# A change to a kernel

A Trainium2 kernel in Tile. Each change is traced through the code before it is run; then its result is given, and at the end why.

## The inputs

From the reference program:

~~~python
D_MODEL = 1024
BATCH = 1
SEQ = 256
DEPTH = 1
PLE_DIM = 256
HEAD_DIM = 64
D_MIX = D_MODEL
SB_HEADS = D_MIX // 2 // HEAD_DIM
RET_HEADS = D_MIX // 2 // HEAD_DIM
SB_WIDTH = SB_HEADS * HEAD_DIM
RET_WIDTH = RET_HEADS * HEAD_DIM
D_IN = 3 * SB_WIDTH + 4 * RET_WIDTH
Q_BLOCK = 128
RET_CHUNK = 128
ROPE_BASE = 10000.0
N_EXPERTS = 32
TOP_K = 4
D_EXPERT = D_MODEL
SWIGLU_LIMIT = 7.0
SWIGLU_ALPHA = 1.702
MOE_BLOCK = 128
EPS = 1e-6
DEPTH_2 = 2
CHUNK = 64
N_MIXERS = 2
N_LAYERS_A = (DEPTH_2 + 1) // 2
N_LAYERS_B = DEPTH_2 // 2
SGU_BLOCK = 128
SGU_WIDTH = 2 * D_MODEL
SGU_GROUPS = 16
SGU_GROUP_DIM = SGU_WIDTH // SGU_GROUPS
RWKV_HEAD_DIM = 64
RWKV_HEADS = D_MODEL // RWKV_HEAD_DIM
DECAY_LORA = 64
AAA_LORA = 64
MV_LORA = 32
GATE_LORA = 128
FFN_HIDDEN = 4 * D_MODEL
RMS_EPS = 1e-6
LN_EPS = 1e-5
GN_EPS = 64e-5
_drawn_inputs = setup_inputs
def setup_inputs(seed=0):
    out = dict(first_inputs(seed))
    for name, value in second_inputs(seed + 1).items():
        if name != "x":
            out[name + "_2"] = value
    return out
def setup_inputs(seed=0):
    import zlib
    import numpy as np
    out = dict(_drawn_inputs(seed))
    spreads = {}
    factors = {'sb_q_gain': 3.634,
     'sb_k_gain': 2.885,
     'b_up_gate': 5.627,
     'b_down': 6.476,
     'g_ple_norm': 8.0,
     'sgu_b_in_2': 6.988,
     'sgu_ln_g_2': 5.258,
     'sgu_ln_b_2': 8.0,
     'rwkv_w_lora_a_2': 8.0,
     'rwkv_w_lora_b_2': 8.0,
     'rwkv_a0_2': 7.311,
     'rwkv_k_k_2': 29.043,
     'rwkv_k_a_2': 5.419,
     'rwkv_ln_g_2': 6.317,
     'rwkv_ln_b_2': 28.106}
    for name, (base, spread) in spreads.items():
        noise = np.random.default_rng([zlib.crc32(name.encode()), seed]).standard_normal(out[name].shape)
        drawn = base * np.exp(spread * noise) if base else spread * noise
        out[name] = __import__('jax').numpy.asarray(drawn.astype(out[name].dtype))
    for name, factor in factors.items():
        out[name] = (out[name] * factor).astype(out[name].dtype)
    return out
~~~

## The kernel

This version passes the check below. Parts that the changes do not touch are left out, as marked.

~~~python
from contextlib import ExitStack
from itertools import chain
import numpy as np
import concourse.bass as bass
import concourse.tile as tile
from concourse import mybir
F32 = mybir.dt.float32
F32R = mybir.dt.float32r
BF16 = mybir.dt.bfloat16
I32 = mybir.dt.int32
U32 = mybir.dt.uint32
AF = mybir.ActivationFunctionType
ALU = mybir.AluOpType
AX = mybir.AxisListType
S = 256
D = 1024
KD = D // 128
NT = S // 128
EXP = 32
# ... lines 20 to 55 left out
def const_tables():
# ... lines 57 to 63 left out
    e = {
        "lt": lt,
        "sel": p[:, None] % 32 == np.arange(EXP)[None, :],
# ... lines 67 to 93 left out
    out, at = {}, 0
# ... lines 95 to 105 left out
class Net:
    def __init__(self, tc, ctx, a):
        self.tc, self.nc, self.ctx, self.a = tc, tc.nc, ctx, a
        self.const = ctx.enter_context(tc.tile_pool(name="const", bufs=1))
        self.wp = ctx.enter_context(tc.tile_pool(name="wp", bufs=RING))
        self.res = ctx.enter_context(tc.tile_pool(name="res", bufs=1))
        self.small = ctx.enter_context(tc.tile_pool(name="small", bufs=2))
        self.ps = ctx.enter_context(tc.tile_pool(name="ps", bufs=1, space=bass.MemoryType.PSUM))
        self.queue, self.live, self.slots, self.rooms = [], [], [], [[self.wp, RING, RING]]
        self.gp, self.grans, self.half, self.got, self.ahead = None, [], 0, [], None
    def stream(self, pieces):
        self.queue += pieces
        self.pump()
    def pump(self):
        while self.queue:
            if self.queue[0][0] == "end":
                self.live.append((*self.queue.pop(0), None))
                continue
            room = next((r for r in self.rooms if r[1]), None)
# ... lines 125 to 128 left out
            if kind == "slot":
                self.slots.append(t)
# ... lines 131 to 133 left out
            self.live.append((kind, v, room))
# ... lines 135 to 137 left out
    def extend(self, pool, n):
        self.rooms.append([pool, n, n])
# ... lines 140 to 142 left out
    def get(self):
        _, v, room = self.live.pop(0)
        self.got.append(room)
# ... lines 146 to 157 left out
    def split(self, src, pool, tag, bufs, engine=None):
# ... lines 159 to 170 left out
    def fill_one(self, engine=None):
# ... lines 172 to 177 left out
        self.grans.append(self.split(v, self.gp, "g", LOOK + 1, engine))
# ... lines 179 to 188 left out
    def granules(self, ctx, side="right"):
        if self.gp:
            return
        self.gp = ctx.enter_context(self.tc.tile_pool(name="gran", bufs=1, side=side))
# ... lines 193 to 196 left out
        ctx.callback(end)
    def mm3(self, out, stat, mov, first, last):
        mm = self.nc.tensor.matmul
        mm(out, stat[0], mov[0], start=first, stop=False)
        mm(out, stat[0], mov[1], start=False, stop=False)
        mm(out, stat[1], mov[0], start=False, stop=last)
    def bank(self, tag, bufs, shape=(128, 512)):
# ... lines 204 to 227 left out
        at, width = offsets([(name, v.shape[1]) for name, v in const_tables()[n].items()])
# ... lines 229 to 251 left out
        rs = self.small.tile([128, NT], F32, tag="rs", name="rs")
# ... lines 253 to 320 left out
    def chunk_T(self, x, after={}):
# ... lines 322 to 331 left out
    def chunk_W(self, x, finish, after={}):
# ... lines 333 to 346 left out
    def splitter(self, src, pool, bufs=3):
        return lambda k: self.split(src[:, k], pool, "xs", bufs)
# ... lines 349 to 359 left out
    def mixers(self, x, xs, room):
        with ExitStack() as ctx, ExitStack() as early:
            self.granules(ctx, "left")
            mr = ctx.enter_context(self.tc.tile_pool(name="mxr", bufs=1))
            mp = early.enter_context(self.tc.tile_pool(name="mx", bufs=1, side="right"))
            def done():
                early.close()
                self.extend(room.enter_context(self.tc.tile_pool(name="more", bufs=1, side="right")), MORE)
            self._mixers(x, xs, mp, mr, done)
    def rope_tables(self, mp):
        nc = self.nc
        pos_i = mp.tile([128, NT], I32, name="pos_i")
# ... lines 372 to 374 left out
        pos = mp.tile([128, NT], F32, name="pos")
        nc.vector.tensor_copy(pos, pos_i)
        tmp = mp.tile([128, 2, 2, NT, 32], F32, name="ang", tag="kT")
# ... lines 378 to 394 left out
        sc = mp.tile([128, 2, NT, 32], F32, name="sc")
        nc.scalar.activation(out=sc, in_=ang, func=AF.Sin)
        rope = {}
        for nm, gname in (("rq", "rq_gain"), ("rk", "rk_gain")):
            tab = mp.tile([128, 2, NT, 64], F32, name="rope" + nm)
# ... lines 400 to 408 left out
    def _mixers(self, x, xs, mp, mr, done):
# ... lines 410 to 413 left out
        z = mp.tile([128, H, 384], F32, name="z", tag="z")
        sp = mp.tile([128, H, 384], F32, name="sp", tag="sp")
        self.load_tables(1, mp)
        qT = xs.rearrange("p t (a s) -> p (t a) s", s=S).rearrange("p (m h) s -> p m h s", h=2)
        nc.gpsimd.memset(qT, 0.0)
        sbq = mp.tile([128, 1], F32, name="sbq")
# ... lines 420 to 437 left out
        def heads(nm):
            pp = psum[nm]
            raw = mp.tile([128, NT, H, HD], F32, name="raw", tag="raw", bufs=3)
            ss = self.small.tile([128, NT * H], F32, tag="ssh", name="ssh")
            for t in range(NT):
                sq = mp.tile([128, H, HD], F32, name="sq", tag="sq", bufs=3)
# ... lines 444 to 454 left out
            if nm[0] == "r":
                rot = mp.tile([128, NT, H, HD], F32, name="rot", tag="raw", bufs=3)
                tab = [rope[nm][:, i].unsqueeze(2).to_broadcast([128, NT, H, HD]) for i in range(2)]
                for t in range(NT):
                    tmp = mp.tile([128, H, HD], F32, name="tmp", tag="sq", bufs=3)
# ... lines 460 to 469 left out
        def heads_T(nm):
            raw = raws[nm]
            out = T[nm] = qT if nm[1] == "q" else mp.tile([128, 4, S], F32, name="kT", tag="kT")
# ... lines 473 to 486 left out
        def values(nm):
            v = V[nm] = mp.tile([128, NT, 576], F32, name=nm)
# ... lines 489 to 596 left out
        rope.update(self.rope_tables(mp))
        self.together((4, chunk("ak")), (4, heads("aq")))
        self.together((4, chunk("rq")), (6, chain(heads_T("aq"), heads("ak"))))
        self.together((4, chunk("rk")), (12, chain(heads_T("ak"), sb_scores())), (5, heads("rq")))
# ... lines 601 to 603 left out
        rsb = self.spread(rs_x, mp)
        self.together((2, values("rv")))
        self.together((4, gate(rsb)), (8, chain(sb_weights(0), sb_weights(4))))
        nc.scalar.activation(out=rgT, in_=rgT, func=AF.Silu)
        yb = mr.tile([128, NT, H, HD], F32, name="yb")
        scs = mp.tile([128, H, 384], F32, name="scs", tag="sp")
# ... lines 610 to 612 left out
        self.together((4, chain(ret_values(0), ret_values(1))))
        self.together((4, chain(sb_values(0), sb_values(2))), (6, chain(normed(0), normed(1))))
# ... lines 615 to 621 left out
        def finish(t, c, p):
# ... lines 623 to 625 left out
            nc.gpsimd.tensor_copy(xs[:, t, c * 512 : (c + 1) * 512], o)
        self.proj_T(get, KD, finish, then=lambda: self.turn_ahead(x))
    def route(self, x, mp, tp_):
# ... lines 629 to 638 left out
        rs = mp.tile([128, NT], F32, name="mrs")
        nc.vector.tensor_copy(rs, self.factors())
        lg = tp_.tile([128, NT, EXP], F32, name="lg")
        gates = mp.tile([128, NT, EXP], F32, name="gates")
        mask = tp_.tile([128, NT, EXP], F32, name="mask")
        mask16 = tp_.tile([128, NT, EXP], BF16, name="mask16")
        rank = mp.tile([128, NT, EXP], F32, name="rank")
# ... lines 646 to 679 left out
        yield rank, gates, rs
# ... lines 681 to 685 left out
        for t in range(NT):
            nc.vector.tensor_scalar(top[:, t, 0:4], top[:, t, 0:4], sums[:, t : t + 1], None, op0=ALU.mult)
            nc.vector.tensor_tensor(hot[:, t], hot[:, t], top[:, t, 0:4].unsqueeze(2).to_broadcast([128, 4, EXP]), op=ALU.mult)
            nc.vector.tensor_reduce(out=gates[:, t], in_=hot[:, t].rearrange("p j e -> p e j"), axis=AX.X, op=ALU.add)
        most = mp.tile([1, 1], F32, name="most")
        self.most = mp.tile([1, 1], I32, name="most_i")
        nc.vector.tensor_reduce(out=most, in_=p[0:1, 128 : 128 + EXP], axis=AX.X, op=ALU.max)
        nc.vector.tensor_copy(self.most, most)
        yield
    def down_biases(self, x, gates, pool):
        nc = self.nc
        gT = pool.tile([EXP, S], F32, name="gT")
        p = self.tp()
        for t in range(NT):
            nc.tensor.transpose(p[:EXP, t * 128 : (t + 1) * 128], gates[:, t], self.tab("ident"))
        nc.vector.tensor_copy(gT, p[:EXP, :S])
        yield
        for t in range(NT):
            for c in range(2):
                p = self.ms()
                nc.tensor.matmul(p, gT[:, t * 128 : (t + 1) * 128], self.bd[:, c * 512 : (c + 1) * 512], start=True, stop=True)
                o = x[:, t, c * 512 : (c + 1) * 512]
                nc.vector.tensor_tensor(o, o, p, op=ALU.add)
            yield
    def moe_consts(self, res):
        nc, a = self.nc, self.a
        self.load_tables(4, res)
        self.wr = res.tile([128, KD + 3, EXP], F32, name="wr")
        nc.gpsimd.memset(self.wr[:, KD:], 0.0)
        nc.gpsimd.dma_start(out=self.wr[:, :KD], in_=a["w_router"][0].rearrange("(k p) e -> p k e", p=128))
        self.lt16 = res.tile([128, 128], BF16, name="lt16")
        nc.gpsimd.tensor_copy(self.lt16, self.tab("lt"))
        self.ones16 = res.tile([128, 128], BF16, name="ones16")
        nc.gpsimd.memset(self.ones16, 1.0)
        self.sel16 = res.tile([96, EXP], BF16, name="sel16")
        nc.gpsimd.tensor_copy(self.sel16, self.tab("sel")[:96])
    def expert_biases(self, pool):
        nc, a = self.nc, self.a
        self.bu = pool.tile([EXP, 2 * D], F32, name="bu_f")
        nc.gpsimd.dma_start(out=self.bu, in_=a["b_up_gate"][0])
        self.bd = pool.tile([EXP, D], F32, name="bd")
        nc.gpsimd.dma_start(out=self.bd, in_=a["b_down"][0])
    def up_biases(self, pool, tmp):
        nc = self.nc
        self.bu16 = pool.tile([96, 2 * D], BF16, name="bu16")
        h = tmp.tile([EXP, 2 * D], BF16, name="bu_h")
        for j in range(3):
            nc.vector.tensor_copy(h, self.bu)
            nc.vector.tensor_copy(self.bu16[j * 32 : (j + 1) * 32], h)
            if j < 2:
                nc.vector.tensor_tensor(self.bu, self.bu, h, op=ALU.subtract)
    def onehot(self, slots, rs, engine=None):
        o = self.ma.tile([128, NT, 2, CAP], F32, name="oh", tag="oh")
        for i, (rank, e) in enumerate(slots):
            for t in range(NT):
                (engine or self.nc.gpsimd).tensor_scalar(
                    o[:, t, i], self.tab("iota"), rank[:, t, e : e + 1], rs[:, t : t + 1], op0=ALU.is_equal, op1=ALU.mult
                )
        return o.rearrange("p t i s -> p t (i s)")
    def gated_onehot(self, slots, gates, engine=None):
        g = self.ma.tile([128, NT, 2, CAP], F32, name="go", tag="go")
        for i, (rank, e) in enumerate(slots):
            for t in range(NT):
                (engine or self.nc.gpsimd).tensor_scalar(
                    g[:, t, i], self.tab("iota"), rank[:, t, e : e + 1], gates[:, t, e : e + 1], op0=ALU.is_equal, op1=ALU.mult
                )
        return g.rearrange("p t i s -> p t (i s)")
    def gather(self, o, xs, xeT):
        nc = self.nc
        for c in range(2):
            p = self.tp()
            for j in range(4):
                f0 = (4 * c + j) * 128
                for t in range(NT):
                    nc.tensor.matmul(p[:, j * 128 : (j + 1) * 128], xs[:, t, f0 : f0 + 128], o[:, t], start=t == 0, stop=t == NT - 1)
            g = self.col("g_ffn")[:, 4 * c : 4 * c + 4].unsqueeze(2).to_broadcast([128, 4, 128])
            nc.vector.tensor_tensor(xeT[:, 4 * c : 4 * c + 4], p.rearrange("p (j s) -> p j s", j=4), g, op=ALU.mult)
            yield
    def gate_T(self, go, goT):
        nc = self.nc
        p = self.tp()
        for t in range(NT):
            nc.tensor.transpose(p[:, t * 128 : (t + 1) * 128], go[:, t], self.tab("ident"))
        nc.scalar.activation(out=goT, in_=p[:, :S], func=AF.Copy)
# ... lines 770 to 776 stand in the diff
        for k in range(KD):
            w = next(pieces)
            for n, p in enumerate(banks):
                for i in range(2):
                    nc.tensor.matmul(
                        p[i * 64 : i * 64 + 64], xeT[:, k, i * CAP : (i + 1) * CAP], w[i][:, 0, n * 512 : (n + 1) * 512],
                        start=k == 0, stop=False,
                    )
            if k < KD - 1:
# ... lines 786 to 791 stand in the diff
                nc.tensor.matmul(
                    p[i * 64 : i * 64 + 64], sel[i].to_broadcast([96, CAP]), self.bu16[:, n * 512 : (n + 1) * 512], start=False, stop=True
                )
        h = self.mp.tile([128, D], F32, name="h", tag="h")
        for c in range(2):
            g = self.mp.tile([128, 512], F32, name="g", tag="g", bufs=2)
            l = self.mp.tile([128, 512], F32, name="l", tag="l", bufs=2)
            o = h[:, c * 512 : (c + 1) * 512]
            nc.vector.tensor_scalar(g, banks[c], 7.0, None, op0=ALU.min)
            nc.scalar.activation(out=o, in_=g, func=AF.Sigmoid, scale=1.702)
            nc.vector.tensor_scalar(l, banks[2 + c], 7.0, -7.0, op0=ALU.min, op1=ALU.max)
            nc.vector.scalar_tensor_tensor(l, l, 1.0, g, op0=ALU.add, op1=ALU.mult)
            nc.vector.tensor_tensor(o, l, o, op=ALU.mult)
        return h
    def down(self, h, pieces):
        nc = self.nc
        hT = self.mp.tile([128, KD, 128], F32, name="hT", tag="hT")
        for c in range(2):
            p = self.tp()
            for j in range(4):
                nc.tensor.transpose(p[:, j * 128 : (j + 1) * 128], h[:, c * 512 + j * 128 :][:, :128], self.tab("ident"))
            nc.vector.tensor_copy(hT[:, 4 * c : 4 * c + 4].rearrange("p j s -> p (j s)"), p)
        banks = [self.acc() for _ in range(2)]
        for k in range(0, KD, 2):
            w = next(pieces)
            for kk in range(2):
                for c, p in enumerate(banks):
                    for i in range(2):
                        nc.tensor.matmul(
                            p[i * 64 : i * 64 + 64], hT[:, k + kk, i * CAP : (i + 1) * CAP], w[i][:, kk, c * 512 : (c + 1) * 512],
                            start=k + kk == 0, stop=k + kk == KD - 1,
                        )
        next(pieces)
        y = self.mp.tile([128, D], F32, name="y", tag="y")
        for c, p in enumerate(banks):
            nc.scalar.activation(out=y[:, c * 512 : (c + 1) * 512], in_=p, func=AF.Copy)
        return y
    def combine(self, x, y, goT):
        nc = self.nc
        for c in range(2):
            for t in range(NT):
                p = self.ms()
                nc.tensor.matmul(p, goT[:, t * 128 : (t + 1) * 128], y[:, c * 512 : (c + 1) * 512], start=True, stop=True)
                o = x[:, t, c * 512 : (c + 1) * 512]
                nc.vector.tensor_tensor(o, o, p, op=ALU.add)
                yield
    def moe(self, x, xs, room, opened, aside={}):
        nc, tc, a = self.nc, self.tc, self.a
        with ExitStack() as ctx:
            self.extend(room.enter_context(tc.tile_pool(name="rest", bufs=1, side="right")), REST)
            m1 = ctx.enter_context(tc.tile_pool(name="moe1", bufs=1))
            self.ma = ctx.enter_context(tc.tile_pool(name="moea", bufs=1))
            pair = lambda e: [(rank, e), (rank, e + 1)]
            with tc.tile_pool(name="moe0", bufs=1) as m0:
                steps = self.route(x, m1, m0)
                rank, gates, rs = next(steps)
                xeT, goT = self.slot_tiles()
# ... lines 849 to 872 stand in the diff
                    self.overflow(x, xs, rank, gates, rs)
                    (xeT, goT), steps = prepared(e)
                    for _ in steps:
# ... lines 876 to 882 stand in the diff
                    self.withdraw()
                if e == 10:
                    room.close()
                    opened()
                if e in aside:
                    aside[e]()
            for _ in range(3):
                next(more)
            self.turn_ahead(x)
            next(more)
            self.fill()
    def pair_pieces(self):
        for n in range(12):
            yield self.get(), self.get()
            self.free()
            self.free()
            if n in (7, 11):
                yield None
    def overflow(self, x, xs, rank, gates, rs):
        nc, tc, a = self.nc, self.tc, self.a
        most = nc.values_load(self.most, min_val=0, max_val=S)
        with tc.If(most > CAP):
            with tc.tile_pool(name="ovf", bufs=1) as op, tc.For_i(0, EXP, 1) as e:
                re = op.tile([128, NT, 1], F32, name="re")
                ge = op.tile([128, NT, 1], F32, name="ge")
                se = op.tile([96, 1], BF16, name="se")
                nc.gpsimd.dma_start(out=re, in_=rank[:, :, bass.ds(e, 1)], allow_slow_non_contiguous=True)
                nc.gpsimd.dma_start(out=ge, in_=gates[:, :, bass.ds(e, 1)], allow_slow_non_contiguous=True)
                nc.gpsimd.dma_start(out=se, in_=self.sel16[:, bass.ds(e, 1)], allow_slow_non_contiguous=True)
                def pieces():
                    for n in range(12):
                        w = op.tile([128, PIECE], F32, tag="ow", name="ow")
                        src, nk = (a["w_up_gate"], 1) if n < 8 else (a["w_down"], 2)
                        r0 = n % 8 * nk * 128
                        w = w.rearrange("p (k n) -> p k n", k=nk)
                        nc.gpsimd.dma_start(
                            out=w, in_=src[0][bass.ds(e, 1), r0 : r0 + nk * 128].rearrange("a (k p) n -> p (a k) n", p=128)
                        )
                        yield w, w
                        if n in (7, 11):
                            yield None
                for base in range(CAP, S, 2 * CAP):
                    ps = pieces()
                    slots = []
                    for b in (base, base + CAP):
                        r = op.tile([128, NT, 1], F32, name="rb", tag="rb", bufs=2)
                        nc.gpsimd.tensor_scalar(r, re, -float(b), None, op0=ALU.add)
                        slots.append((r, 0))
                    xeT, goT = self.slot_tiles()
                    for _ in chain(self.gather(self.onehot(slots, rs), xs, xeT), self.gate_T(self.gated_onehot(slots, ge), goT)):
                        pass
                    for _ in self.combine(x, self.down(self.up([se, se], xeT, ps), ps), goT):
                        pass
    def ple_ahead(self, pool):
        nc, tc, a = self.nc, self.tc, self.a
        self.pe = pool.tile([128, NT, D], F32, name="pe")
        with tc.tile_pool(name="plea", bufs=1) as pp:
            p = pp.tile([128, NT, 256], F32, name="p")
            nc.gpsimd.dma_start(out=p, in_=a["p"][0, 0].rearrange("(t p) d -> p t d", p=128))
            pt = self.tp()
            for k in range(2):
                for t in range(NT):
                    nc.tensor.transpose(pt[:, (k * NT + t) * 128 :][:, :128], p[:, t, k * 128 : (k + 1) * 128], self.tab("ident"))
            pT = pp.tile([128, 2, S], F32, name="pT")
            nc.vector.tensor_copy(pT.rearrange("p k s -> p (k s)"), pt)
            w = self.get()
            for t in range(NT):
                for c in range(2):
                    b = self.ms()
                    for k in range(2):
                        nc.tensor.matmul(
                            b, pT[:, k, t * 128 : (t + 1) * 128], w[:, k, c * 512 : (c + 1) * 512], start=k == 0, stop=k == 1
                        )
                    nc.vector.tensor_copy(self.pe[:, t, c * 512 : (c + 1) * 512], b)
            self.free()
    def ple(self, x):
        nc, tc, a = self.nc, self.tc, self.a
        with ExitStack() as ctx:
            pp = ctx.enter_context(tc.tile_pool(name="ple", bufs=1))
            self.granules(ctx)
            xT, late = self.to_T3(x, self.col("g_ple"), pp)
            self.fill()
            gate = pp.tile([128, NT, D], F32, name="gate")
            rs, done = None, []
            def finish(t, c, b):
                cs = slice(c * 512, (c + 1) * 512)
                o = gate[:, t, cs]
                nc.scalar.activation(out=o, in_=b, func=AF.Sigmoid, scale=rs[:, t : t + 1])
                nc.vector.tensor_tensor(o, o, self.pe[:, t, cs], op=ALU.mult)
                nc.vector.tensor_tensor(x[:, t, cs], x[:, t, cs], o, op=ALU.add)
                done.append((t, c))
                if len(done) > 1:
                    self.square(x, *done[-2])
            def get(k):
                nonlocal rs
                if k == 1:
                    late()
                if k == 2:
                    self.load_sqrt()
                    self.squares(x)
                    rs = self.factors()
                    self.ssq = self.small.tile([128, NT, 2], F32, tag="ssq", name="ssq")
                return [v[:, k] for v in xT]
            self.proj_T(get, KD, finish)
            self.turn_ahead(x)
            self.square(x, *done[-1])
    def ffn(self, x, gain, then=None):
        nc, tc = self.nc, self.tc
        with ExitStack() as ctx:
            fp = ctx.enter_context(tc.tile_pool(name="ffn", bufs=1))
            self.granules(ctx)
            xT, late = self.to_T3(x, gain, fp)
            self.fill()
            rs = self.factors()
            rs2 = fp.tile([128, NT], F32, name="rs2")
            nc.vector.tensor_tensor(rs2, rs, rs, op=ALU.mult)
            h = fp.tile([128, 32, S], F32, name="h1")
            for n in range(8):
                def finish(m, p):
                    r = fp.tile([128, S], F32, tag="relu", name="relu", bufs=3)
                    nc.scalar.activation(out=r, in_=p, func=AF.Relu)
                    nc.vector.tensor_tensor(h[:, 4 * n + m], r, r, op=ALU.mult)
                self.chunk_W(xT, finish, {} if n else {0: late})
            self.proj_T(self.splitter(h, fp), 32, self.add_to(x, rs2), then=then)
    def sgu_consts(self, res):
        nc, tc, a = self.nc, self.tc, self.a
        self.wsT = res.tile([128, 16, 128], F32, name="wsT")
        self.se = res.tile([128, 16, 128], F32, name="sgu_e")
        with tc.tile_pool(name="sguw", bufs=1) as sp:
            ws = sp.tile([128, 16, 128], F32, name="ws")
            nc.gpsimd.dma_start(out=ws, in_=a["sgu_w_s_2"][0].rearrange("g i j -> i g j"))
            nc.vector.memset(ws[0:64, :, 64:128], 0.0)
            nc.gpsimd.dma_start(out=self.se, in_=a["sgu_b_s_2"][0:1].partition_broadcast(128).rearrange("p a g i -> p (a g) i"))
            for g in range(0, 16, 4):
                p = self.tp()
                for j in range(4):
                    nc.tensor.transpose(p[:, j * 128 : (j + 1) * 128], ws[:, g + j], self.tab("ident"))
                nc.vector.tensor_copy(self.wsT[:, g : g + 4].rearrange("p g i -> p (g i)"), p)
            for g in range(0, 16, 4):
                p = self.ms()
                nc.tensor.matmul(p, self.tab("ones"), self.wsT[:, g : g + 4].rearrange("p g i -> p (g i)"), start=True, stop=True)
                for j in range(4):
                    nc.vector.scalar_tensor_tensor(
                        self.se[:, g + j], p[:, j * 128 : (j + 1) * 128], self.col("sgu_b")[:, g + j : g + j + 1], self.se[:, g + j],
                        op0=ALU.mult, op1=ALU.add,
                    )
    def sgu_bias(self, tile):
        self.vb = tile.rearrange("p t d -> p (t d)").rearrange("p (c n) -> p c n", n=512)
        self.nc.gpsimd.dma_start(
            out=self.vb.rearrange("p c n -> p (c n)"),
            in_=self.a["sgu_b_in_2"][:, 2048:].partition_broadcast(128).rearrange("p a n -> p (a n)"),
        )
    def sgu(self, x):
        nc, tc, a = self.nc, self.tc, self.a
        with ExitStack() as ctx:
            sp = ctx.enter_context(tc.tile_pool(name="sgu", bufs=1))
            self.granules(ctx)
            xT, late = self.to_T3(x, self.col("nmix")[:, 0:8], sp)
            self.fill()
            rs = self.factors()
            u = sp.tile([128, 16, S], F32, name="u")
# ... lines 1044 to 1050 stand in the diff
                    nc.vector.scalar_tensor_tensor(o, p, rs[:, t : t + 1], self.vb[:, c], op0=ALU.mult, op1=ALU.add)
                    nc.scalar.activation(out=o, in_=o, func=AF.Gelu)
                    nc.vector.bn_stats(out=st[:, t, c], in_=o)
            mv = sp.tile([128, NT, 2], F32, name="mv")
            rv = sp.tile([128, NT], F32, name="rv")
            for t in range(NT):
                nc.vector.bn_aggr(out=mv[:, t], in_=st[:, t])
            self.rstd(rv, mv[:, :, 1], 1, 1e-5)
            for t in range(NT):
                for c in range(4):
                    o = v[:, t, c * 512 : (c + 1) * 512]
                    nc.gpsimd.tensor_scalar(o, o, mv[:, t, 0:1], rv[:, t : t + 1], op0=ALU.subtract, op1=ALU.mult)
            for n in range(4):
                def finish(m, p):
                    m += 4 * n
                    z = sp.tile([128, S], F32, tag="gate", name="gate", bufs=3)
                    nc.vector.tensor_tensor(z, p, rsb, op=ALU.mult)
                    nc.scalar.activation(out=u[:, m], in_=z, func=AF.Gelu, bias=self.col("sgu_bu")[:, m : m + 1])
                self.chunk_W(xT, finish)
            def gated(g):
                p = self.ms() if g % 2 else self.tp()
                for t in range(NT):
                    nc.tensor.matmul(p[:, t * 128 : (t + 1) * 128], v[:, t, g * 128 : (g + 1) * 128], self.wsT[:, g], start=True, stop=True)
                s = sp.tile([128, NT, 128], F32, tag="gate", name="gate", bufs=3)
                nc.vector.scalar_tensor_tensor(
                    s, p[:, :S].rearrange("p (t i) -> p t i", t=NT), self.col("sgu_g")[:, g : g + 1],
                    self.se[:, g].unsqueeze(1).to_broadcast([128, NT, 128]), op0=ALU.mult, op1=ALU.add,
                )
                nc.vector.tensor_tensor(u[:, g], u[:, g], s.rearrange("p t i -> p (t i)"), op=ALU.mult)
                return self.split(u[:, g], sp, "xs", 3)
            ahead = [gated(0), gated(1)]
            def get(k):
                if k + 2 < 16:
                    ahead.append(gated(k + 2))
                return ahead.pop(0)
            self.proj_T(get, 16, self.add_to(x), then=lambda: self.turn_ahead(x))
    def rwkv(self, x, gc):
        with ExitStack() as ctx:
            rp = ctx.enter_context(self.tc.tile_pool(name="rk", bufs=1))
            self._rwkv(x, rp, gc, ctx)
        self.give(7)
    def _rwkv(self, x, rp, gc, ctx):
        nc, tc, a = self.nc, self.tc, self.a
        NCH, C, HP = 4, 64, 8
        ident = self.tab("ident")
        small, col = self.small, self.col
        mm = nc.tensor.matmul
        left, right, late = ExitStack(), ExitStack(), ExitStack()
        self.granules(gc)
        self.load_tables(2, rp)
        sel = self.tab("sel64")
        ar = rp.tile([128, 2, HP, S], F32, name="ar")
        kz = rp.tile([128, 34, C], F32, name="kz")
        sg = rp.tile([128, S], F32, name="sg")
        pc = rp.tile([128, HP, NCH], F32, name="pc")
        bon = rp.tile([128, NCH, 8], F32, name="bon")
        bonus = rp.tile([128, HP, 2], F32, name="bonus")
        ka1 = rp.tile([128, HP], F32, name="ka1")
        kk, r = ar[:, 0], ar[:, 1]
        k2 = kz[:, 1:33].rearrange("p (m c) t -> p m (c t)", m=HP)
        tiles = [self.scratch() for _ in range(7)]
        view = lambda t: t.rearrange("p (m s) -> p m s", m=HP)
        kka, pinv, cum = (view(t) for t in tiles[:3])
        xA, xB = ([view(t).bitcast(F32R) for t in tiles[i : i + 2]] for i in (3, 5))
        for b in (0, 33):
            nc.gpsimd.tensor_copy(kz[:, b], sel)
        rm2 = right.enter_context(tc.tile_pool(name="rm2", bufs=1, side="right"))
        rm = left.enter_context(tc.tile_pool(name="rm", bufs=1))
        self.load_tables(3, rm)
        la = rm.tile([128, KD, 128], F32, name="la")
        lam = rm.tile([128, KD, 128], F32, name="lam")
        lb = rm.tile([128, D], F32, name="lb")
        gla = rm.tile([128, KD, 128], F32, name="gla")
        lo = rm.tile([128, 2 * S], F32, name="lo")
        hT = rm.tile([128, KD, S + 1], F32, name="rhT")
        xx = rm.tile([128, KD, S], F32, name="xx")
        xg = rm.tile([128, KD, S], F32, name="xg")
        xm = rm.tile([128, KD, S], F32, name="xm")
        for o, wa, wb in ((0, "rwkv_w_lora_a_2", "rwkv_w_lora_b_2"), (64, "rwkv_a_lora_a_2", "rwkv_a_lora_b_2")):
            nc.sync.dma_start(out=la[:, :, o : o + 64], in_=a[wa][0].rearrange("(k p) n -> p k n", p=128))
# ... lines 1131 to 1134 left out
        rs = self.factors()
        diag = []
        for t in range(NT):
            diag.append(small.tile([128, 128], F32, tag="diag", name="diag"))
# ... lines 1139 to 1246 left out
        right.close()
# ... lines 1248 to 1251 left out
        left.close()
        rb = left.enter_context(tc.tile_pool(name="rb", bufs=1))
# ... lines 1254 to 1330 left out
        rb2 = left.enter_context(tc.tile_pool(name="rb2", bufs=1))
# ... lines 1332 to 1378 left out
        for c in range(NCH):
# ... lines 1380 to 1383 left out
            next(work)
# ... lines 1385 to 1410 left out
        gc.close()
# ... lines 1412 to 1419 left out
        rc = left.enter_context(tc.tile_pool(name="rc", bufs=1))
# ... lines 1421 to 1442 left out
        def maps(c):
# ... lines 1444 to 1460 left out
            def total(g, j0):
# ... lines 1462 to 1464 left out
                for j in range(2):
                    m = 4 * g + j0 + j
                    kt = kz[:, 1 + m * NCH + c]
                    lo, hi = (kt, sel) if g == 0 else (sel, kt)
                    for half in range(1 if last else 2):
                        o = q[:, j * 256 + half * 128 :][:, :128]
                        m1, m2 = (dpc[:, m], bB[:, c, m]) if half else (heads(br, m), heads(be, m))
                        mm(o[0:64], lo, m1, start=True, stop=False)
                        mm(o[64:128], hi, m1, start=True, stop=False)
# ... lines 1474 to 1537 left out
        first, out = maps(0), values_out()
        for _ in range(2):
            next(first)
        for _ in range(4):
            next(first)
            next(out)
        nc.gpsimd.memset(vx[0][64:128, 0], 0.0)
        nc.gpsimd.memset(vx[1][0:64, 0], 0.0)
        self.together((4, first), (2, gated(0)))
# ... lines 1547 to 1553 left out
        before = normed(c - 1)
        self.together((2, before))
        left.close()
        self.granules(gc)
        xp = ctx.enter_context(tc.tile_pool(name="ro", bufs=1))
        xs = [[xp.tile([128, S], F32R, name=f"xs{k}{i}") for i in range(2)] for k in range(KD)]
        def operand(k, t, engine=None):
            ts = slice(t * 128, t * 128 + 128)
            return self.split_to(yT[:, k, ts], *[v[:, ts] for v in xs[k]], engine)
# ... lines 1563 to 1572 left out
        w.append(self.grans.pop(0))
        self.together((4, last[1]))
        def begun(product):
            for t in range(NT):
# ... lines 1577 to 1580 left out
                for k in range(ahead):
                    for n in range(2):
                        product(t, n, k, w[k], xs[k])
        def get(k):
            for t in range(NT):
                operand(k, t)
            return xs[k]
        self.proj_T(get, KD, self.add_to(x), (ahead, begun), lambda: self.turn_ahead(x))
    def together(self, *streams):
        steps = []
        for j, (n, _, *first) in enumerate(streams):
            first = first[0] if first else 0
            steps += [(first + (1 - first) * i / n, j) for i in range(n)]
        for _, j in sorted(steps):
            next(streams[j][1])
# ... lines 1596 to 1600 left out
        rs = self.factors()
# ... lines 1602 to 1620 left out
def raw(pieces):
    return [("raw", ap) for _, ap in pieces]
# ... lines 1623 to 1648 left out
def network(tc, a, out):
    with ExitStack() as ctx, tc.manual_schedule():
        net = Net(tc, ctx, a)
# ... lines 1652 to 1656 left out
        with ExitStack() as gc:
            with ExitStack() as c:
                mx = c.enter_context(tc.tile_pool(name="moex", bufs=1))
                xs = mx.tile([128, NT, D], F32, name="xs")
                net.moe_consts(mx)
                room = ExitStack()
                net.mixers(x, xs, room)
                def opened():
                    net.granules(gc)
                    net.sc = c.enter_context(tc.tile_pool(name="sguc", bufs=1, side="right"))
                net.moe(x, xs, room, opened, {12: lambda: net.ple_ahead(net.sc), 16: lambda: net.sgu_consts(net.sc)})
                net.sgu_bias(xs)
# ... lines 1669 to 1672 left out
            with tc.tile_pool(name="fin", bufs=1) as fp:
# ... lines 1674 to 1676 left out
def kernel(**inputs):
    import concourse.bacc as bacc
    from concourse.bass_utils import run_bass_kernel_spmd
# ... lines 1680 to 1691 left out
~~~

## The check

Each version is built for the chip and then run in the instruction-level simulator with its race detector on. The run must end, and the outputs must be finite and agree with the reference within bounds. A version can fail by a data race, a semaphore race, a deadlock, NaN or inf, wrong values, a read of memory that it has not written, or a refusal by the build. The simulator fills memory that was never written with NaN and refuses most reads of bytes that still belong to an earlier tile. Tile gives a tile its slot at its first write; tiles of one tag take their slots in the order in which the code first writes them, while other ready work may be reordered; a deadlock over slots is found when the kernel is built. The race detector takes semaphore waits and drains, with what follows from them, as order. Queue order serves between TensorE's matmuls and transposes, except in the row-tile case below; on another engine it does not order a compute instruction's write after an earlier compute instruction's read, whatever the distance. It also counts as data races, when nothing orders them, two engines on one PSUM bank and 32-partition quadrant, reads included; two matmuls from different row tiles of one tiling mode into one bank and quadrant; and two Pool instructions in which different Q7 cores both read or both write the same 16 partitions, the cores being counted from each operand's start partition. A wait on an engine's compute instruction covers its earlier compute instructions. Most reads of SBUF or PSUM bytes last written under another tensor's name are refused, padding included.

## Change 1, to the kernel above

~~~diff
--- before.py
+++ after.py
@@ -770,7 +770,7 @@
         yield
     def slot_tiles(self):
         return self.ma.tile([128, KD, 128], F32, name="xeT", tag="xeT", bufs=2), self.ma.tile([128, S], F32, name="goT", tag="goT", bufs=2)
-    def up(self, sel, xeT, pieces, between=()):
+    def up(self, sel, xeT, pieces, between=(), behind=None):
         nc = self.nc
         between = iter(between)
         banks = [self.acc() for _ in range(4)]
@@ -786,6 +786,8 @@
                 next(between, None)
         for _ in between:
             pass
+        if behind:
+            behind()
         next(pieces)
         for n, p in enumerate(banks):
             for i in range(2):
@@ -849,24 +851,27 @@
                 gather = self.gather(self.onehot(pair(0), rs, nc.vector), xs, xeT)
                 next(gather)
                 next(steps)
-            with tc.tile_pool(name="moeb", bufs=1) as mb:
-                self.expert_biases(mb)
-                go = self.gated_onehot(pair(0), gates)
-                self.up_biases(m1, mb)
-                first = self.down_biases(x, gates, mb)
-                next(first)
-            self.mp = ctx.enter_context(tc.tile_pool(name="moe", bufs=1))
+            biases = ExitStack()
+            mb = biases.enter_context(tc.tile_pool(name="moeb", bufs=1))
+            self.expert_biases(mb)
+            go = self.gated_onehot(pair(0), gates, nc.vector)
+            self.up_biases(m1, mb)
+            def behind():
+                biases.close()
+                self.mp = ctx.enter_context(tc.tile_pool(name="moe", bufs=1))
             more = ()
             def prepared(e):
                 xeT, goT = self.slot_tiles()
                 oh, go = self.onehot(pair(e), rs), self.gated_onehot(pair(e), gates)
                 return (xeT, goT), chain(self.gather(oh, xs, xeT), self.gate_T(go, goT))
             for e in range(0, EXP, 2):
-                between = [more] if e else [gather, self.gate_T(go, goT), first]
+                between = [more] if e else [gather, self.down_biases(x, gates, mb)]
                 if e + 2 < EXP:
                     if e + 4 < EXP:
                         nxt, steps = prepared(e + 2)
                         between.append(steps)
+                    if not e:
+                        between.append(self.gate_T(go, goT))
                 else:
                     for _ in more:
                         pass
@@ -876,7 +881,7 @@
                         pass
                 pieces = self.pair_pieces()
                 sel = [self.sel16[:, e + i : e + i + 1] for i in range(2)]
-                h = self.up(sel, xeT, pieces, chain(*between))
+                h = self.up(sel, xeT, pieces, chain(*between), None if e else behind)
                 more = self.combine(x, self.down(h, pieces), goT)
                 xeT, goT = nxt
                 if e == 8:
@@ -1044,7 +1049,7 @@
             v = sp.tile([128, NT, 2048], F32, name="v")
             st = sp.tile([128, NT, 4, 6], F32, name="st")
             for c in range(4):
-                if c == 1:
+                if c == 2:
                     rsb = self.spread(rs, sp)
                 for t, p in enumerate(self.chunk_T(xT, {} if c else {1: late})):
                     o = v[:, t, c * 512 : (c + 1) * 512]
~~~

### Trace

1. Hunks in order.
 - `up` signature: new argument `behind=None`. No buffer is touched.
 - `up` body: `behind()` is called after `between` is drained and before `next(pieces)`. It concerns the pools "moeb" and "moe".
 - `moe` setup: "moeb" moves to an `ExitStack`. `gated_onehot(pair(0), ...)` moves from Pool to `nc.vector` (tag "go" in `self.ma`). `down_biases` is no longer begun there. `behind` closes "moeb" and opens "moe".
 - `moe` loop: at e = 0 `between` is `[gather, down_biases]`, then `steps`, then `gate_T(go, goT)`. Touched: tags "go", "oh", "xeT", "goT", the PSUM tiles of `tp()` and `ms()`, and `x`.
 - `moe` call: `None if e else behind` is passed.
 - `sgu`: `rsb = self.spread(rs, sp)` moves from c == 1 to c == 2.

2. Pool lifetimes. "moeb" holds `bu_f` (32 partitions, 8192 bytes per row), `bd` (4096), `bu_h` (4096) and `gT` (1024), 17408 bytes in all. "moe" holds h 4096, g 2 x 2048, l 2 x 2048, hT 4096 and y 4096, 20480 bytes. "moe" still opens only after "moeb" closes, so "moeb" occupies space that later takes the larger pool. Is anything else opened on the left between the two? The printed lines before `behind()` call `prepared(2)`, `pair_pieces` and `up`, none of which opens a pool. The stack order is kept.

3. Who reads "moeb" after it closes? `self.bd` and `gT` are read in `down_biases`. `for _ in between: pass` drains that before `behind()`. The bias matmuls that end `up` read `self.bu16`, which lives in `m1`. `self.mp` is first used at `h = self.mp.tile(...)`, after `behind()` has set it. Both names are valid when used.

4. `gated_onehot` on `nc.vector`: a `tensor_scalar` on the SBUF table `iota` with two [128, 1] F32 scalars, output F32 in SBUF. Vector already runs the same form through `onehot(pair(0), rs, nc.vector)`. The operands are legal. `gates` is finished by the second `next(steps)`, which runs before this call.

5. Trips of `between` at e = 0. `gather` has already had one `next`, so its c = 0 half is issued. The chain now gives one step for gather c = 1, three for `down_biases` (the transposes, then t = 0 and t = 1), two for the gather of pair 2, one for `gate_T` of pair 2, and one for `gate_T` of pair 0. That is eight steps. `up` takes one after each of k = 0..6, and the drain takes the eighth. The k = 4 matmuls need gather c = 1, which was issued after k = 0; that holds.

6. Which `go` does each generator hold? Inside `prepared`, `oh, go = ...` are locals, so its `gate_T(go, goT)` holds go2 and goT2. The added `between.append(self.gate_T(go, goT))` binds the outer `go`, go0, and the outer `goT`, goT0, since `xeT, goT = nxt` runs only later. The names are right, but the order is `steps` first and go0's transposes last.

7. Slots of tag "go". `g = self.ma.tile([128, NT, 2, CAP], F32, name="go", tag="go")` gives no `bufs`, and `self.ma` is opened with `bufs=1`. There is one slot. go0 takes it at its first write on Vector. go2, first written on Pool in `prepared(2)`, needs that slot after go0 is released. Release depends on every accessor of go0, and these include the PE transposes in `gate_T(go0, goT0)`.

8. Does that wait already point forward before the change? Yes: `prepared(2)` was called before `up` ran `gate_T(go0)`, so Pool waited for PE instructions standing later in the code. The PE order there was gather c = 1, gate_T(go0), bias matmuls, gather of pair 2, gate_T(go2). Pool's wait was met by a transpose that needed nothing from go2, so there was no cycle.

9. The PE order now is gather c = 1, bias transposes and matmuls, gather of pair 2, transposes of go2, transposes of go0. The gather of pair 2 reads oh2. Pool writes oh2 before go2, into the single "oh" slot that gather c = 1 frees, so this part proceeds.

10. The next PE step is `nc.tensor.transpose(p[...], go[:, t], ...)` with go2. It needs Pool's go2 writes. Those need the slot of go0, whose release needs the go0 transposes. Those stand behind the go2 transposes on the same engine, and the Trainium skill's page on TensorE states that matmuls start and complete in program order, with only weight loads pulled ahead. The circle is: go2 transpose waits on go2 write, which waits on go0 release, which waits on go0 transpose, which waits behind the go2 transpose.

11. Could a reordering place the go0 transposes first? `network` runs under `tc.manual_schedule()`, which points to code order. Even with freedom, both `gate_T` calls take `p = self.tp()` when their bodies run: go2's call first, go0's second. The definition of `tp` is left out. If the tiles share its tag, go0's PSUM tile may not be first written before go2's, and go2's first write is the blocked transpose. More PSUM buffers would not change the order of first writes.

12. Does a second "goT" slot help? `slot_tiles` has `bufs=2` for xeT and goT, so goT0 and goT2 coexist. That frees the output but not the input tag "go". Moving go0's own write to Vector does not alter its readers either. The cycle stands.

13. `down_biases` beside the loop: `o = x[...]` is updated on Vector from `ms()` tiles before `combine` of pair 0 is issued, so the additions are ordered on the same data by Tile. `self.bd` is loaded earlier by DMA, and `gT` is written by the Vector copy before its matmuls.

14. `sgu`: the first read of `rsb` in the printed lines is `tensor_tensor(z, p, rsb, ...)`, after the whole c loop. Creating it at c = 2 still precedes that. The body of `spread` is left out; `rs` is unchanged between.

15. Weighing. The pool move, the Vector one-hot and the `rsb` move close on printed lines. The order of the two `gate_T` generators against the single "go" slot gives a circular wait in the first pair, before any output exists. Tile would add waits rather than let go2 overwrite go0, so neither wrong values nor a race is expected. The forecast is a deadlock over slots, found when the kernel is built.

Verdict before the run: it deadlocks (chance of passing: 4 in 100).

### Result

The version deadlocked.

~~~text
DeadlockException: Deadlock detected!
Tile go_1511 (needed by I-1512, InstTensorScalarPtr from kernel.py::749) is waiting for a slot of tag 'go' (without tag= or offset=, a tile's tag is its name) of pool 'moea' (bufs=1); all of that tag's slots are held by go_1489.
Tile w_1671 (needed by I-1672, InstDMACopy from kernel.py::133) is waiting for a slot of tag 'w' (without tag= or offset=, a tile's tag is its name) of pool 'wp' (bufs=9); all of that tag's slots are held by w_1232, w_1288, w_1538, w_1540, w_1555, w_1557, w_1573, w_1575, w_1653.
If the tiles on a line above must be live at the same time, raise bufs= for their tag or give some of them another tag.
  line 1693, in kernel: with tile.TileContext(nc) as tc:
~~~

## Trying a fix

Step 10 found this, resting on step 7: go_1511 is go2, first written by I-1512, and go_1489 is go0 in the one slot of tag "go" of "moea". The w_1671 line likely follows from the stalled PE. A repair must put go0's transposes before pair 2's steps.

~~~diff
--- before.py
+++ after.py
@@ -866,11 +866,9 @@
                 return (xeT, goT), chain(self.gather(oh, xs, xeT), self.gate_T(go, goT))
             for e in range(0, EXP, 2):
-                between = [more] if e else [gather, self.down_biases(x, gates, mb)]
+                between = [more] if e else [gather, self.down_biases(x, gates, mb), self.gate_T(go, goT)]
                 if e + 2 < EXP:
                     if e + 4 < EXP:
                         nxt, steps = prepared(e + 2)
                         between.append(steps)
-                    if not e:
-                        between.append(self.gate_T(go, goT))
                 else:
                     for _ in more:
~~~

The go0 transposes now follow only gather c = 1 and the down biases, none of which reads go2 or oh2, so the "go" slot is released before PE reaches pair 2. The eight steps and all pool sizes stay the same. No bufs count rises, so no space is added. What remains is a fault the deadlock hid, in the later opening of "moe" or in the left-out body of `spread`; both look sound. Chance of passing: 88 in 100.

The patched version passed the check.

The pass confirms that, with the go0 transposes before pair 2's steps, the slot is released and no second fault shows; the patched version was not run on a chip. The patch cures the fault and gives up the late go0 transposes. The forecast's "follow only gather c = 1 and the down biases" is false: the up matmuls of k = 0..4 precede them too. Its view of `spread` guessed at a left-out body. The sentence "A repair must put go0's transposes before pair 2's steps" is too strict: they need only stand before go2's transposes, so between pair 2's gather and its `gate_T` would also break this cycle, as would `bufs=2` for "go"; neither was tested.

## Why change 1 failed

A tile's slot is taken at its first write, as the stated check has it, and Tile releases it only after every access to the tile. With one slot, the older tile's last access may therefore not wait, directly or through an engine's order, on the newer tile's first write. Here go0's transposes stood behind go2's on PE. Before the change `gate_T(go, goT)` preceded `steps` on PE, which kept Pool's forward wait safe.

On a chip. The build stops while the instructions are being ordered, so no program exists and nothing reaches a chip.

The trace in hindsight. The forecast was right. Steps 7 and 10 decided it, on the order from steps 5 and 6, and they hold. Recounted: 1 gather step, 3 for `down_biases`, 2 for the next gather and 1 for each `gate_T` make 8, seven taken after k = 0..6 and one in the drain. The "moeb" sum of 17408 bytes and the "moe" sum of 20480 hold. Step 11 rested partly on the left-out body of `tp` and on a guess about `manual_schedule`; the result settles that no reordering rescued the cycle. Step 14 left the body of `spread` open; the patched version keeps `if c == 2` and passes, so that move is harmless under this check. The stalled "w" ring was not foreseen.

To carry over. When work on tiles of one tag with one slot is reordered, find for each tile the older one whose slot it must take. No access to that older tile may wait for the newer tile's first write, whether through data, another slot or the order of an engine. On an in-order engine that reads both, the older tile's last reader must come before the newer tile's first reader.
